# A change to a kernel

A Trainium2 kernel in Tile. Each change is traced through the code before it is run; then its result is given, and at the end why.

## The inputs

From the reference program:

~~~python
D_MODEL = 1024
BATCH = 1
SEQ = 2048
DEPTH = 2
CTX_LEN = 256
GRID_W = 64
HG_HEADS = 4
HG_DK = 64
HG_DV = 64
HG_W = HG_HEADS * HG_DV
MLA_HEADS = 4
MLA_NOPE = 128
MLA_ROPE = 64
MLA_DV = 128
MLA_Q_RANK = 256
MLA_KV_RANK = 128
MLA_QK = MLA_NOPE + MLA_ROPE
MLA_W = MLA_HEADS * MLA_DV
MLA_SCALE = MLA_QK ** -0.5
GLA_HEADS = 4
GLA_DK = 32
GLA_DV = 64
GLA_GATE_RANK = 16
GLA_TAU = 16.0
GLA_W = GLA_HEADS * GLA_DV
MIX_W = HG_W + MLA_W + GLA_W
CHUNK = 64
Q_BLOCK = 128
ROPE_BASE = 10000.0
ROPE_FREQS = MLA_ROPE // 4
NORM_EPS = 1e-6
FORGET_MIN = 1e-6
DEEPNORM_ALPHA = (2 * DEPTH) ** 0.25
DEEPNORM_BETA = (8 * DEPTH) ** -0.25
IN_SPLITS = (HG_HEADS * HG_DK, HG_HEADS * HG_DK, HG_HEADS * HG_DK, HG_W, HG_W,
             MLA_Q_RANK, MLA_KV_RANK, MLA_ROPE, MLA_W,
             GLA_HEADS * GLA_DK, GLA_HEADS * GLA_DK, GLA_W, GLA_GATE_RANK, GLA_GATE_RANK, GLA_W)
IN_W = sum(IN_SPLITS)
kernel_name = "hymba_hgrn2_mla_gla_prefix_trunk"
F32 = jnp.float32
def setup_inputs(seed: int = 0) -> dict:
    key = jax.random.key(seed)
    ks = jax.random.split(key, 19)
    def nrm(k, shape, s):
        return jax.random.normal(k, shape, F32) * s
    D = D_MODEL
    return {
        "x": nrm(ks[0], (BATCH, SEQ, D), 1.0),
        "c": nrm(ks[1], (BATCH, D), 1.0),
        "ctx": nrm(ks[2], (BATCH, CTX_LEN, D), 1.0),
        "c_ctx": nrm(ks[3], (D,), 1.0),
        "w_mod": nrm(ks[4], (DEPTH, D, 3 * D), 0.5 * D ** -0.5),
        "b_mod": nrm(ks[5], (DEPTH, 3 * D), 0.02),
        "w_in": nrm(ks[6], (DEPTH, D, IN_W), D ** -0.5),
        "w_out": nrm(ks[7], (DEPTH, MIX_W, D), DEEPNORM_BETA * MIX_W ** -0.5),
        "ln_g": 1.0 + nrm(ks[8], (DEPTH, D), 0.02),
        "ln_b": nrm(ks[9], (DEPTH, D), 0.02),
        "hg_lb_logits": nrm(ks[10], (DEPTH, 2, HG_HEADS * HG_DK), 0.5),
        "hg_norm_g": 1.0 + nrm(ks[11], (DEPTH, HG_DV), 0.02),
        "mla_q_norm_g": 1.0 + nrm(ks[12], (DEPTH, MLA_Q_RANK), 0.02),
        "mla_kv_norm_g": 1.0 + nrm(ks[13], (DEPTH, MLA_KV_RANK), 0.02),
        "mla_w_uq": nrm(ks[14], (DEPTH, MLA_Q_RANK, MLA_HEADS * MLA_QK), MLA_Q_RANK ** -0.5),
        "mla_w_ukv": nrm(ks[15], (DEPTH, MLA_KV_RANK, MLA_HEADS * (MLA_NOPE + MLA_DV)),
                          MLA_KV_RANK ** -0.5),
        "gla_w_a2": nrm(ks[16], (DEPTH, 2, GLA_GATE_RANK, GLA_HEADS * GLA_DK),
                         GLA_GATE_RANK ** -0.5),
        "gla_b_a": nrm(ks[17], (DEPTH, 2, GLA_HEADS * GLA_DK), 0.1),
        "gla_norm_g": 1.0 + nrm(ks[18], (DEPTH, GLA_DV), 0.02),
    }
def setup_inputs(seed=0):
    import zlib
    import numpy as np
    out = dict(_drawn_inputs(seed))
    spreads = {}
    factors = {'ctx': 8.0,
     'c_ctx': 8.0,
     'b_mod': 8.0,
     'hg_lb_logits': 8.0,
     'hg_norm_g': 8.0,
     'mla_q_norm_g': 8.0,
     'mla_kv_norm_g': 8.0,
     'mla_w_uq': 8.0,
     'mla_w_ukv': 3.131,
     'gla_w_a2': 6.224,
     'gla_b_a': 8.0,
     'gla_norm_g': 8.0}
    for name, (base, spread) in spreads.items():
        noise = np.random.default_rng([zlib.crc32(name.encode()), seed]).standard_normal(out[name].shape)
        drawn = base * np.exp(spread * noise) if base else spread * noise
        out[name] = __import__('jax').numpy.asarray(drawn.astype(out[name].dtype))
    for name, factor in factors.items():
        out[name] = (out[name] * factor).astype(out[name].dtype)
    return out
~~~

## The kernel

This version passes the check below. Parts that the changes do not touch are left out, as marked.

~~~python
from contextlib import ExitStack
import concourse.bass as bass
import concourse.tile as tile
from concourse import mybir
from concourse.masks import make_identity
F32 = mybir.dt.float32
F32R = mybir.dt.float32r
U8 = mybir.dt.uint8
AF = mybir.ActivationFunctionType
ALU = mybir.AluOpType
AX = mybir.AxisListType
PSUM = bass.MemoryType.PSUM
DRAM = bass.MemoryType.DRAM
P = 128
D = 1024
KD = D // P
CTX = 256
NCT = CTX // P
DEPTH = 2
TCOLS = 1024
NCOLS = 2016
ALPHA = float((2 * DEPTH) ** 0.25)
# ... lines 23 to 29 stand in the diff
        pd[1] = parts
    return bass.AP(ap.tensor, ap.offset + offset, [pd] + [list(d) for d in dims])
class Route:
    def __init__(self, make, *groups):
# ... lines 34 to 38 left out
    def tile(self, shape, dtype, tag=None, bufs=1, name=None):
        return self.pools[tag or name].tile(shape, dtype, tag=tag or name, bufs=bufs, name=name)
class Trunk:
    def __init__(self, ctx, tc, io, nlat):
        self.tc = tc
        self.nc = tc.nc
        self.io = io
# ... lines 46 to 51 stand in the diff
        self.constants()
    def pool(self, ctx, psum=False):
        self.npool += 1
        kw = dict(space=PSUM) if psum else {}
        return ctx.enter_context(self.tc.tile_pool(name=f"pool{self.npool}", bufs=1, reuse_waits="tile", **kw))
    def split(self, hi, lo, src, hi_eng="act", lo_eng="dve"):
        nc = self.nc
        if hi_eng == "act":
            nc.scalar.copy(hi, src)
        else:
            nc.vector.tensor_copy(hi, src)
        if lo_eng == "pool":
            nc.gpsimd.tensor_tensor(lo, src, hi, op=ALU.subtract)
        else:
            nc.vector.tensor_tensor(lo, src, hi, op=ALU.subtract)
    def rsqrt(self, pool, v, n, name):
        r = pool.tile([P, n], F32, tag=name, name=name)
        self.nc.gpsimd.tensor_tensor(r, v, self.mhalf[:, :n], op=ALU.pow)
        return r
    def constants(self):
# ... lines 72 to 83 stand in the diff
            nc.sync.dma_start(out=mf, in_=io["lmask"])
            nc.vector.tensor_copy(self.mask, mf)
    def scratch(self, l):
        d, c, nt = self.dpool, self.cpool, self.nt
        S = {}
# ... lines 89 to 102 stand in the diff
        nc, io, c = self.nc, self.io, self.cpool
        cs = c.tile([P, 2, KD], F32, name="cs")
        nc.sync.dma_start(out=cs[:, 0], in_=io["c"][0].rearrange("(k p) -> p k", p=P))
        nc.sync.dma_start(out=cs[:, 1], in_=io["c_ctx"].rearrange("(k p) -> p k", p=P))
        self.sc = c.tile([P, KD, 2], F32, name="sc")
        nc.scalar.activation(self.sc.rearrange("p k i -> p i k"), cs, AF.Sigmoid)
        nc.vector.tensor_mul(self.sc, self.sc, cs.rearrange("p i k -> p k i"))
    def mod_first(self, S, R, ps, first):
        nc, io = self.nc, self.io
        pm = [ps.tile([2, 512], F32, tag="pj", bufs=4, name="pm") for _ in range(4)]
# ... lines 113 to 121 left out
        row = R.tile([2, 2 * D], F32, tag="srow", name="mrow")
        pt = ps.tile([P, 2 * KD, 2], F32, tag="tz", name="pmt")
# ... lines 124 to 186 left out
        lb = c.tile([P, 4], F32, name="lb")
        nc.vector.tensor_tensor(lb, lg[:, 0], lg[:, 1], op=ALU.add)
        nc.vector.tensor_tensor(lb, lb, lg[:, 0], op=ALU.subtract)
        nc.vector.tensor_scalar(lb, lb, 0.0, 1.0, op0=ALU.max, op1=ALU.min)
        oml = c.tile([P, 4], F32, name="oml")
# ... lines 192 to 295 left out
    GROUPS = ([(TCOLS + 1536, 224), (TCOLS + 1760, 256)] + [(256 * g, 256) for g in range(4)]
              + [(TCOLS + 256 * g, 256) for g in range(6)])
    NGROUP = len(GROUPS)
    def group_weights(self, l, R, g, first=False):
        nc = self.nc
        c0, n = self.GROUPS[g]
# ... lines 302 to 310 left out
    def normed_pair(self, l, S, R, ps, pr, plain=False):
# ... lines 312 to 317 left out
            st = R.tile([P, 2, 6], F32, tag="st", bufs=2, name="st")
            for i in range(2):
                nc.vector.bn_stats(st[:, i, :], xt[:, i * 512:(i + 1) * 512])
            mv = R.tile([P, 2], F32, tag="mv", bufs=2, name="mv")
# ... lines 322 to 348 left out
    def split_pair(self, R, hf, hi_eng="dve"):
# ... lines 350 to 355 left out
    def group(self, l, S, R, ps, g, w, h, pairs):
        nc = self.nc
        c0, n = self.GROUPS[g]
        skip = l == DEPTH - 1 and (g in (1, 2) or g > 7)
        def natural(pr):
            pj = ps.tile([P, 2, 256], F32, tag="pj", bufs=4, name="pj")
            for j in range(2):
                tk = slice(j * P, (j + 1) * P)
                for k in range(KD):
                    for a, b in ((0, 0), (0, 1), (1, 0)):
                        nc.tensor.matmul(pj[:, j, :n], h[pr][a][:, k, tk], w[b][:, k, :n],
                                         start=(k == 0 and a + b == 0), stop=(k == KD - 1 and a == 1))
            return pj
        def transposed(pr):
            pj = ps.tile([P, 2, 256], F32, tag="pj", bufs=4, name="pj")
            for j in range(2):
                cs = slice(j * P, (j + 1) * P)
                for k in range(KD):
                    for a, b in ((0, 0), (1, 0), (0, 1)):
                        nc.tensor.matmul(pj[:, j, :], w[b][:, k, cs], h[pr][a][:, k, :],
                                         start=(k == 0 and a + b == 0), stop=(k == KD - 1 and b == 1))
# ... lines 377 to 391 stand in the diff
            elif g == 1:
# ... lines 393 to 425 stand in the diff
                    nc.vector.tensor_copy(o, pj)
                else:
                    nc.scalar.activation(o, pj, AF.Silu)
                    if g < 10:
                        gc = S["gcat"][:, (g - 8) * 256:(g - 7) * 256]
                        nc.vector.tensor_tensor(o, o, gc.unsqueeze(1).to_broadcast([P, 2, 256]), op=ALU.mult)
                dst = S["nat"][pr * 256:pr * 256 + 256, (g - 6) * 256:(g - 5) * 256]
                nc.sync.dma_start(out=dst.rearrange("(j p) n -> p j n", p=P), in_=o)
            yield
        if g == 0:
            self.gla_decay(S, R, xs, pairs)
    def rope(self, pool, out, src, t, per_tile):
# ... lines 438 to 446 left out
        ta = pool.tile([P, 4, 64], F32, tag="ropa", name="ropa")
        tb = pool.tile([P, 4, 64], F32, tag="ropb", name="ropb")
# ... lines 449 to 460 left out
        ss = pool.tile([P, 2], F32, tag="ss", bufs=2, name="ss")
# ... lines 462 to 465 left out
    def key_latents(self, S, pp, ps, pj, pr, xs):
# ... lines 467 to 485 left out
        pt = ps.tile([P, 4, P], F32, tag="tr", bufs=2, name="ptl")
# ... lines 487 to 491 left out
        tt = pp.tile([P, 4, P], F32, tag="ltt", bufs=2, name="ltt")
# ... lines 493 to 499 left out
        tk = slice(pr * 256, pr * 256 + 256)
        nc.sync.dma_start(out=S["kT"][:, :, tk], in_=tt.rearrange("p (c j) n -> p c (j n)", c=2))
        nc.sync.dma_start(out=S["kN"][:, t:t + 2, :], in_=cn)
    def query_latents(self, S, pp, ps, pj, pr):
# ... lines 504 to 509 left out
        pt = ps.tile([P, 2, 2, P], F32, tag="tr", bufs=2, name="ptl")
        for b in range(2):
            for j in range(2):
                nc.tensor.transpose(pt[:, b, j, :], cn[:, j, b * P:(b + 1) * P], self.ident)
        tt = pp.tile([P, 2, 256], F32, tag="ltt", bufs=2, name="ltt")
        nc.scalar.copy(tt, pt.rearrange("p b j n -> p b (j n)"))
        nc.sync.dma_start(out=S["cqT"][:, :, pr * 256:pr * 256 + 256], in_=tt)
    def gla_decay(self, S, pp, xs, pairs):
        nc = self.nc
        n = len(pairs)
        for d in range(2):
            x = xs[:, d, :n, :]
            a = pp.tile([P, 3, 256], F32, tag="gab", name="gab")[:, :n, :]
            nc.vector.scalar_tensor_tensor(out=a, in0=x, scalar=-1.0, in1=x, op0=ALU.mult, op1=ALU.max)
            nc.scalar.activation(a, a, AF.Exp, scale=-1.0)
# ... lines 525 to 734 stand in the diff
        cq = ap.tile([P, 2, 256], F32, tag="cq", bufs=2, name="cq")
        nc.sync.dma_start(out=cq, in_=S["cqT"][:, :, t * P:t * P + 256])
        ch = ap.tile([P, 2, 256], F32R, tag="cqh", name="cqh")
        cl = ap.tile([P, 2, 256], F32R, tag="cql", name="cql")
        self.split(ch, cl, cq)
        G["qh"], G["ql"] = [], []
        for hp in range(2):
            qh = ap.tile([P, 2, 256], F32R, tag="qh", bufs=4, name="qh")
            ql = ap.tile([P, 2, 256], F32R, tag="ql", bufs=4, name="ql")
            pq = aps.tile([P, 2, 256], F32, tag="mi", name="pq")
# ... lines 745 to 755 left out
        for j in range(2):
            pr = aps.tile([P, 256], F32, tag="mi", name="pr")
            tk = slice(j * P, (j + 1) * P)
# ... lines 759 to 764 left out
            src = pr.rearrange("p (h f) -> p h f", h=4)
# ... lines 766 to 770 left out
            pt = aps.tile([P, 4, P], F32, tag="mi", name="ptq")
            for h in range(4):
                nc.tensor.transpose(pt[:, h, :], qn[:, h].rearrange("p i f -> p (i f)"), self.ident)
            rh = ap.tile([P, 4, P], F32R, tag="rh", bufs=3, name="rh")
            rl = ap.tile([P, 4, P], F32R, tag="rl", bufs=3, name="rl")
            self.split(rh, rl, pt)
            G["rh"].append(rh)
            G["rl"].append(rl)
        return G
    def attend(self, S, K, ap, aps, G, t, j):
        nc = self.nc
        nk = CTX if t < NCT else self.nt
        nch = nk // P
        tk = slice(j * P, (j + 1) * P)
        mg = ap.tile([P, 512], F32, tag="mg", bufs=2, name="mg")
        nc.sync.dma_start(out=mg, in_=S["nat"][t * P:(t + 1) * P, 1024:1536])
        ym = ap.tile([P, 512], F32, tag="ym", bufs=2, name="ym")
        for hp in range(2):
            pexp, rinv = [], []
            for i in range(2):
                h = 2 * hp + i
                sx = ap.tile([P, self.nt], F32, tag="sx", bufs=3, name="sx")
                mx = ap.tile([P, 8], F32, tag="mx", bufs=2, name="mx")
                nb = 0
                for s in range(0, nk, 512):
                    n = min(512, nk - s)
                    pss = aps.tile([P, 512], F32, tag="s", bufs=2, name="pss")
                    ks = slice(s, s + n)
                    nc.tensor.matmul(pss[:, :n], G["qh"][hp][:, i, tk], K["cth"][:, ks], start=True, stop=False)
                    nc.tensor.matmul(pss[:, :n], G["qh"][hp][:, i, tk], K["ctl"][:, ks], start=False, stop=False)
                    nc.tensor.matmul(pss[:, :n], G["ql"][hp][:, i, tk], K["cth"][:, ks], start=False, stop=False)
                    nc.tensor.matmul(pss[:, :n], G["rh"][j][:, h, :], K["ks"][:, ks], start=False, stop=False)
                    nc.tensor.matmul(pss[:, :n], G["rl"][j][:, h, :], K["ks"][:, ks], start=False, stop=True)
# ... lines 804 to 806 left out
                nm = ap.tile([P, 1], F32, tag="nm", bufs=2, name="nm")
# ... lines 808 to 829 left out
                pt = aps.tile([P, 2, 2, P], F32, tag="pt", bufs=2, name="ptp")
# ... lines 831 to 842 left out
            po = aps.tile([P, 2, P], F32, tag="mi", name="poa")
# ... lines 844 to 852 left out
    def mix(self, l, S):
        nc = self.nc
        with ExitStack() as ctx:
            rp = self.pool(ctx)
# ... lines 857 to 859 left out
            with self.tc.high_priority(offset=self.AHEAD):
                K = {nm: ap.tile([P, self.nt], F32R, name=nm) for nm in ("cth", "ctl", "ks", "cnh", "cnl")}
                src = (S["kT"][:, 0, :], S["kT"][:, 1, :], S["kN"].rearrange("p t n -> p (t n)"))
# ... lines 863 to 865 left out
                for i in range(3):
                    if i == 1:
                        G = self.query_group(S, ap, ps, order[0])
                    for s in range(0, self.nt, 512):
                        n = min(512, self.nt - s)
                        ks = slice(s, s + n)
                        w = ap.tile([P, 512], F32, tag="cq", bufs=2, name="kraw")[:, :n]
                        (nc.scalar if i % 2 else nc.sync).dma_start(out=w, in_=src[i][:, ks])
                        if i == 1:
                            nc.scalar.copy(K["ks"][:, ks], w)
                            nc.vector.tensor_tensor(K["ks"][64:128, ks], w[64:128, :], K["ks"][64:128, ks],
                                                    op=ALU.subtract)
# ... lines 878 to 886 stand in the diff
                    for j in range(2):
                        if j == 1 and i + 1 < len(order):
                            nxt = self.query_group(S, ap, ps, order[i + 1])
                        yield from self.attend(S, K, ap, ps, G, t + j, j)
                    G = nxt
            def recurrence():
# ... lines 893 to 908 stand in the diff
            for _ in att:
                pass
    def output(self, l, S):
        nc, io = self.nc, self.io
        last = l == DEPTH - 1
        with ExitStack() as ctx:
# ... lines 915 to 925 left out
            src = io["w_out"][l].rearrange("(k p) n -> p k n", p=P)
            for k in range(KD):
                w = R.tile([P, D], F32, tag="yt", bufs=2, name="woraw")
                nc.sync.dma_start(out=w, in_=src[:, k, :])
                for i, ws in enumerate((wh, wl)):
                    tag, n = ("woa", 11) if 2 * k + i < 11 else ("wob", 5)
                    ws.append(R.tile([P, D], F32R, tag=tag, bufs=n, name="wo"))
# ... lines 933 to 951 left out
            for t in tiles:
# ... lines 953 to 961 left out
                for n in range(2):
                    cs = slice(n * 512, (n + 1) * 512)
# ... lines 964 to 972 left out
                mv = R.tile([P, 2], F32, tag="mvo", bufs=2, name="mvo")
                nc.vector.bn_aggr(mv, st)
                ve = R.tile([P, 1], F32, tag="veo", bufs=2, name="veo")
                nc.vector.tensor_scalar(ve, mv[:, 1:2], EPS, None, op0=ALU.add)
                rs = self.rsqrt(R, ve, 1, "rso")
                dst = io["out"][0][(t - NCT) * P:(t - NCT + 1) * P, :] if last else self.xs_next[rows, :]
                parts = 2 if last and t == tiles[-1] else 1
                zs = [slice(i * D // parts, (i + 1) * D // parts) for i in range(parts)]
                for cs in zs:
                    nc.vector.scalar_tensor_tensor(out=z[:, cs], in0=z[:, cs], scalar=mv[:, 0:1], in1=lng[:, cs],
                                                   op0=ALU.subtract, op1=ALU.mult)
                for cs in zs:
                    nc.vector.scalar_tensor_tensor(out=z[:, cs], in0=z[:, cs], scalar=rs, in1=lnb[:, cs],
                                                   op0=ALU.mult, op1=ALU.add)
                    nc.sync.dma_start(out=dst[:, cs], in_=z[:, cs])
    AHEAD = 600
# ... lines 989 to 995 stand in the diff
        S = [self.scratch(l) for l in range(DEPTH)]
        self.silu_columns()
        for l in range(DEPTH):
            self.project(l, S[l], S[1] if l == 0 else None)
            self.mix(l, S[l])
            if l < DEPTH - 1:
                self.xs_next = self.dpool.tile([self.nt, D], F32, name=f"xs{l}")
            self.output(l, S[l])
            if l < DEPTH - 1:
                self.xs = self.xs_next
def host_arrays(i):
# ... lines 1007 to 1012 left out
    col = {n: np.arange(cuts[j], cuts[j + 1]) for j, n in enumerate(names)}
    def heads(a, b):
        r = []
        for e in range(2):
            for s in range(4):
                h, src = (2 * s + e, a) if s < 2 else (2 * e + s - 2, b)
# ... lines 1019 to 1028 left out
    lb = g["hg_lb_logits"].reshape(depth, 2, 2, 128)
# ... lines 1030 to 1034 left out
    cs, sn = np.cos(ang).astype(f), np.sin(ang).astype(f)
    j = np.arange(64)
    masks = []
    for lv in range(6):
        c = 1 << lv
        same = (j[:, None] // (2 * c)) == (j[None, :] // (2 * c))
        masks.append(same & ((j[:, None] // c) != (j[None, :] // c)))
    mask = np.stack(masks, 1).astype(np.float32)
# ... lines 1043 to 1061 left out
def build(nc, arrays, nlat):
    io = {}
    for name, a in arrays.items():
        io[name] = nc.dram_tensor(f"in_{name}_dram", a.shape, mybir.dt.from_np(a.dtype), kind="ExternalInput").ap()
    io["out"] = nc.dram_tensor("out_0_dram", (1, nlat, D), F32, kind="ExternalOutput").ap()
# ... lines 1067 to 1076 left out
~~~

## The check

Each version is built for the chip and then run in the instruction-level simulator with its race detector on. The run must end, and the outputs must be finite and agree with the reference within bounds. A version can fail by a data race, a semaphore race, a deadlock, NaN or inf, wrong values, a read of memory that it has not written, or a refusal by the build. The simulator fills memory that was never written with NaN and refuses most reads of bytes that still belong to an earlier tile. Tile gives a tile its slot at its first write; tiles of one tag take their slots in the order in which the code first writes them, while other ready work may be reordered; a deadlock over slots is found when the kernel is built.

## Change 1, to the kernel above

~~~diff
--- before.py
+++ after.py
@@ -23,7 +23,8 @@
 SCALE = float(192.0 ** -0.5)
 EPS = 1e-6
 FMIN = 1e-6
-SEG = 128
+SEG = 256
+NCH = SEG // 64
 def view(ap, offset, dims, parts=None):
     pd = list(ap.ap[0])
     if parts is not None:
@@ -46,6 +47,7 @@
         self.nlat = nlat
         self.nt = CTX + nlat
         self.ntiles = self.nt // P
+        self.npairs = self.ntiles // 2
         self.cpool = ctx.enter_context(tc.tile_pool(name="cpool", bufs=1))
         self.npool = 0
         self.dpool = ctx.enter_context(tc.tile_pool(name="dpool", bufs=1, space=DRAM))
@@ -72,12 +74,8 @@
         nc, io, c = self.nc, self.io, self.cpool
         self.ident = c.tile([P, P], F32, name="ident")
         make_identity(nc, self.ident)
-        self.mhalf = c.tile([P, 8], F32, name="mhalf")
+        self.mhalf = c.tile([P, 16], F32, name="mhalf")
         nc.vector.memset(self.mhalf, -0.5)
-        self.hm = c.tile([P, 2], F32, name="hm")
-        for r in range(4):
-            for i in range(2):
-                nc.vector.memset(self.hm[32 * r:32 * r + 32, i:i + 1], float(32.0 ** -0.5) if r % 2 == i else 0.0)
         self.mask = c.tile([P, 6, 64], U8, name="mask")
         with self.tc.tile_pool(name="cm", bufs=1) as cm:
             mf = cm.tile([P, 6, 64], F32, name="mf")
@@ -89,14 +87,14 @@
         S["scT"] = c.tile([P, KD, 2], F32, name=f"scT{l}")
         S["shT"] = c.tile([P, KD, 2], F32, name=f"shT{l}")
         S["gate"] = d.tile([2, D], F32, name=f"gate{l}")
-        S["F"] = d.tile([P, self.ntiles, 2, 3, SEG], F32, name=f"dF{l}")
-        S["K"] = d.tile([P, self.ntiles, 2, 3, SEG], F32, name=f"dK{l}")
-        S["Q"] = d.tile([P, self.ntiles, 4 * SEG], F32, name=f"dQ{l}")
+        S["F"] = d.tile([P, self.npairs, 2, 3, SEG], F32, name=f"dF{l}")
+        S["K"] = d.tile([P, self.npairs, 2, 3, SEG], F32, name=f"dK{l}")
+        S["Q"] = d.tile([P, self.npairs, 3, SEG], F32, name=f"dQ{l}")
         S["nat"] = d.tile([nt, 1536], F32, name=f"dnat{l}")
         S["cqT"] = d.tile([P, 2, nt], F32, name=f"dcq{l}")
         S["kT"] = d.tile([P, 2, nt], F32, name=f"dkT{l}")
         S["kN"] = d.tile([P, self.ntiles, P], F32, name=f"dkN{l}")
-        S["sb"] = d.tile([P, self.ntiles, 2, 3, 64], F32, name=f"dsb{l}")
+        S["sb"] = d.tile([P, self.npairs, NCH, 3, 64], F32, name=f"dsb{l}")
         S["y"] = d.tile([nt, D], F32, name=f"dy{l}")
         return S
     def silu_columns(self):
@@ -377,15 +375,12 @@
             return pj
         def stage():
             return R.tile([P, 2, 256], F32, tag="stg", bufs=4, name="stg")
-        def by_tile(o):
-            return o.rearrange("p j (b n) -> p b j n", b=2)
         if g == 0:
             xs = R.tile([P, 2, 3, 256], F32, tag="gxs", name="gxs")
         for i, pr in enumerate(pairs):
             if skip and 2 * pr < NCT:
                 yield
                 continue
-            tt = slice(2 * pr, 2 * pr + 2)
             pj = transposed(pr) if 2 <= g < 6 else natural(pr)
             if g == 0:
                 self.key_latents(S, R, ps, pj, pr, xs[:, :, i, :])
@@ -393,33 +388,29 @@
                 self.query_latents(S, R, ps, pj, pr)
             elif g == 2:
                 o = stage()
-                nc.scalar.activation(by_tile(o), pj.rearrange("p b (j n) -> p b j n", j=2), AF.Silu)
-                nc.sync.dma_start(out=S["Q"][:, tt, 0:2 * SEG], in_=o)
+                nc.scalar.activation(o, pj, AF.Silu)
+                nc.sync.dma_start(out=S["Q"][:, pr, 0:2, :], in_=o)
             elif g < 5:
                 d = g - 3
-                o, o2 = stage(), stage()
-                src = pj.rearrange("p b (j n) -> p b j n", j=2)
-                nc.scalar.activation(by_tile(o), src, AF.Sigmoid)
-                nc.scalar.activation(by_tile(o2), src, AF.Sigmoid, scale=-1.0)
+                f, k = stage(), stage()
+                nc.scalar.activation(f, pj, AF.Sigmoid)
+                nc.scalar.activation(k, pj, AF.Sigmoid, scale=-1.0)
                 if l > 0:
                     for b in range(2):
                         col = 2 * d + b
-                        f, k = by_tile(o)[:, b], by_tile(o2)[:, b]
-                        nc.vector.tensor_scalar(f, f, S["oml"][:, col:col + 1], S["lb"][:, col:col + 1],
+                        nc.vector.tensor_scalar(f[:, b], f[:, b], S["oml"][:, col:col + 1], S["lb"][:, col:col + 1],
                                                 op0=ALU.mult, op1=ALU.add)
-                        nc.vector.tensor_scalar(k, k, S["oml"][:, col:col + 1], None, op0=ALU.mult)
-                nc.vector.tensor_scalar(o, o, FMIN, None, op0=ALU.max)
-                for nm, src in (("F", o), ("K", o2)):
-                    nc.sync.dma_start(out=S[nm][:, tt, d, 0:2, :].rearrange("p j b n -> p j (b n)"), in_=src)
+                        nc.vector.tensor_scalar(k[:, b], k[:, b], S["oml"][:, col:col + 1], None, op0=ALU.mult)
+                nc.vector.tensor_scalar(f, f, FMIN, None, op0=ALU.max)
+                for nm, src in (("F", f), ("K", k)):
+                    nc.sync.dma_start(out=S[nm][:, pr, 1 - d, 0:2, :], in_=src)
             elif g == 5:
-                o, o2 = stage(), stage()
-                for i in range(2):
-                    nc.scalar.mul(view(o[:], 64 * i, [[SEG, 4], [1, 64]]),
-                                  pj[:, 0].rearrange("p (c n) -> p c n", n=64), self.hm[:, i:i + 1])
-                nc.sync.dma_start(out=S["Q"][:, tt, 2 * SEG:4 * SEG], in_=o)
-                nc.scalar.copy(o2[:, 1], pj[:, 1])
+                o = stage()
+                nc.scalar.mul(o[:, 0], pj[:, 0], float(32.0 ** -0.5))
+                nc.scalar.copy(o[:, 1], pj[:, 1])
+                nc.sync.dma_start(out=S["Q"][:, pr, 2, :], in_=o[:, 0])
                 for d in range(2):
-                    nc.sync.dma_start(out=S["K"][:, tt, d, 2, :], in_=o2[:, 1].rearrange("p (j n) -> p j n", j=2))
+                    nc.sync.dma_start(out=S["K"][:, pr, d, 2, :], in_=o[:, 1])
             else:
                 o = stage()
                 if g < 8:
@@ -525,210 +516,207 @@
             nc.scalar.activation(a, a, AF.Ln, bias=1.0)
             nc.vector.scalar_tensor_tensor(out=a, in0=x, scalar=0.0, in1=a, op0=ALU.min, op1=ALU.subtract)
             nc.scalar.activation(a, a, AF.Exp, scale=1.0 / 16.0)
-            dst = S["F"][:, 2 * pairs[0]:2 * pairs[-1] + 2, d, 2, :]
-            nc.sync.dma_start(out=dst, in_=a.rearrange("p i (j n) -> p (i j) n", j=2))
+            nc.sync.dma_start(out=S["F"][:, pairs[0]:pairs[-1] + 1, 1 - d, 2, :], in_=a)
     def head_rows(self, h):
         e, s = divmod(h, 4)
         if s < 2:
             return slice(s * P + 64 * e, s * P + 64 * e + 64), slice(64 * e, 64 * e + 64), s, h
         r = 64 * e + 32 * (s - 2)
         return slice(2 * P + r, 2 * P + r + 32), slice(r, r + 32), 2, h
-    def chunk_products(self, rp, rps, kT, vt, name):
-        nc = self.nc
-        pk = rps.tile([P, 3, P], F32, tag="mi", name="pk")
+    def chunk_products(self, rp, rps, kT, vt):
+        nc = self.nc
+        kn = rp.tile([P, 2, 3 * P], F32, tag="km", bufs=2, name="kn")
+        for j in range(2):
+            pk = rps.tile([P, 3, P], F32, tag="mi", name="pk")
+            for b in range(3):
+                nc.tensor.transpose(pk[:, b, :], kT[:, b, j * P:(j + 1) * P], self.ident)
+            nc.scalar.copy(kn[:, j], pk.rearrange("p b n -> p (b n)"))
+        pu = rps.tile([P, 2, 512], F32, tag="R", name="pu")
+        for j in range(2):
+            for s in range(4):
+                for e, c in ((0, 0), (1, 1), (1, 0), (0, 1)):
+                    ksl, rows, blk, vb = self.head_rows(4 * e + s)
+                    cs = slice(64 * c, 64 * c + 64)
+                    o = 192 * j + 64 * blk
+                    nc.tensor.matmul(pu[rows, c, o:o + 64], kn[cs, j, ksl], vt[cs, j, vb * 64:vb * 64 + 64],
+                                     start=True, stop=True, tile_position=(64 * c, rows.start))
+        return pu[:, :, 0:384].rearrange("p c (j n) -> p c j n", j=2)
+    def advance(self, to, st, tt, ch, pu):
         for b in range(3):
-            nc.tensor.transpose(pk[:, b, :], kT[:, b, :], self.ident)
-        kn = rp.tile([P, 3 * P], F32, tag="kn", bufs=2, name="kn")
-        nc.scalar.copy(kn, pk.rearrange("p b n -> p (b n)"))
-        pu = [rps.tile([P, 192], F32, tag="R", bufs=2, name=name) for _ in range(2)]
-        for s in range(4):
-            for e, c in ((0, 0), (1, 1), (1, 0), (0, 1)):
-                ksl, rows, blk, vb = self.head_rows(4 * e + s)
-                cs = slice(64 * c, 64 * c + 64)
-                nc.tensor.matmul(pu[c][rows, blk * 64:blk * 64 + 64], kn[cs, ksl],
-                                 vt[cs, vb * 64:vb * 64 + 64], start=True, stop=True,
-                                 tile_position=(64 * c, rows.start))
-        return pu
+            self.nc.vector.scalar_tensor_tensor(
+                out=to[:, b, :], in0=st[:, b, :], scalar=tt[:, b, ch:ch + 1],
+                in1=pu[:, ch % 2, ch // 2, b * 64:b * 64 + 64], op0=ALU.mult, op1=ALU.add)
+    def pair_rows(self, nat, p, c0, c1):
+        return nat[p * SEG:(p + 1) * SEG, c0:c1].rearrange("(j p) n -> p j n", p=P)
     def back_states(self, S, rp, rps):
         nc = self.nc
-        st = rp.tile([P, 2, 3, 64], F32, tag="sbt", bufs=2, name="stb")
-        nc.vector.memset(st[:, 1], 0.0)
-        for t in list(range(NCT))[::-1] + list(range(NCT, self.ntiles))[::-1]:
-            tk = slice(t * P, (t + 1) * P)
-            f = rp.tile([P, 1 + 3 * SEG], F32, tag="fa", bufs=2, name="bf")
+        st = rp.tile([P, 3, 64], F32, tag="sc", bufs=2, name="stc")
+        nc.vector.memset(st, 0.0)
+        L3 = 3 * SEG
+        ncp = NCT // 2
+        for p in list(range(ncp))[::-1] + list(range(ncp, self.npairs))[::-1]:
+            f = rp.tile([P, 1 + L3], F32, tag="fa", name="bf")
             nc.gpsimd.memset(f[:, 0:1], 0.0)
-            nc.sync.dma_start(out=f[:, 1:].rearrange("p (b n) -> p b n", b=3), in_=S["F"][:, t, 1])
-            k = rp.tile([P, 3, SEG], F32, tag="ka", bufs=2, name="bk")
-            nc.sync.dma_start(out=k, in_=S["K"][:, t, 1])
-            vt = rp.tile([P, 512], F32, tag="vg", bufs=2, name="bv")
-            nc.sync.dma_start(out=vt, in_=S["nat"][tk, 0:512])
-            pe = rp.tile([P, 3 * SEG], F32, tag="qa", name="bpe")
-            nc.vector.tensor_tensor_scan(pe, f[:, 0:3 * SEG], self.reset, 0.0, op0=ALU.mult, op1=ALU.max)
-            tt = rp.tile([P, 3, SEG // 64], F32, tag="btt", bufs=2, name="btt")
-            last = [[SEG, 3], [64, SEG // 64]]
+            nc.sync.dma_start(out=f[:, 1:].rearrange("p (b n) -> p b n", b=3), in_=S["F"][:, p, 0])
+            k = rp.tile([P, 3, SEG], F32, tag="ka", name="bk")
+            nc.sync.dma_start(out=k, in_=S["K"][:, p, 0])
+            vt = rp.tile([P, 2, 512], F32, tag="vg", name="bv")
+            nc.sync.dma_start(out=vt, in_=self.pair_rows(S["nat"], p, 0, 512))
+            pe = rp.tile([P, L3], F32, tag="qa", name="bpe")
+            for b in range(3):
+                bs = slice(b * SEG, (b + 1) * SEG)
+                nc.vector.tensor_tensor_scan(pe[:, bs], f[:, bs], self.reset, 0.0, op0=ALU.mult, op1=ALU.max)
+            tt = rp.tile([P, 3, NCH], F32, tag="btt", bufs=2, name="btt")
+            last = [[SEG, 3], [64, NCH]]
             nc.vector.tensor_tensor(tt, view(pe[:], 63, last), view(f[:], 64, last), op=ALU.mult)
             kf = k.rearrange("p b n -> p (b n)")
             nc.vector.tensor_tensor(kf, kf, pe, op=ALU.mult)
-            pu = self.chunk_products(rp, rps, k, vt, "pub")
-            nxt = rp.tile([P, 2, 3, 64], F32, tag="sbt", bufs=2, name="stb")
-            for c, to in ((1, st[:, 0]), (0, nxt[:, 1])):
-                for b in range(3):
-                    nc.vector.scalar_tensor_tensor(
-                        out=to[:, b, :], in0=st[:, 1, b, :] if c else st[:, 0, b, :], scalar=tt[:, b, c:c + 1],
-                        in1=pu[c][:, b * 64:b * 64 + 64], op0=ALU.mult, op1=ALU.add)
-            nc.sync.dma_start(out=S["sb"][:, t], in_=st)
-            st = nxt
-            yield
+            pu = self.chunk_products(rp, rps, k, vt)
+            sb = rp.tile([P, NCH, 3, 64], F32, tag="sbt", bufs=2, name="stb")
+            nc.scalar.copy(sb[:, NCH - 1], st)
+            for ch in range(NCH)[::-1]:
+                to = sb[:, ch - 1] if ch else rp.tile([P, 3, 64], F32, tag="sc", bufs=2, name="stc")
+                self.advance(to, sb[:, ch], tt, ch, pu)
+            st = to
+            nc.sync.dma_start(out=S["sb"][:, p], in_=sb)
+            yield 1.0
     def recur(self, l, S, rp, rps):
         nc = self.nc
         L3 = 3 * SEG
-        L4 = 4 * SEG
-        st = rp.tile([P, 3, 64], F32, tag="sf", bufs=4, name="stf")
+        st = rp.tile([P, 3, 64], F32, tag="sc", bufs=2, name="stc")
         nc.vector.memset(st, 0.0)
-        for t in range(self.ntiles):
-            tk = slice(t * P, (t + 1) * P)
-            need = l < DEPTH - 1 or t >= NCT
-            fa = rp.tile([P, 2, 3, SEG], F32, tag="fa", bufs=2, name="fa")
-            nc.sync.dma_start(out=fa, in_=S["F"][:, t])
-            ka = rp.tile([P, 2, 3, SEG], F32, tag="ka", bufs=2, name="ka")
-            nc.sync.dma_start(out=ka, in_=S["K"][:, t])
-            vt = rp.tile([P, 1024], F32, tag="vg", bufs=2, name="vg")
+        for p in range(self.npairs):
+            need = l < DEPTH - 1 or p >= NCT // 2
+            fa = rp.tile([P, 2, 3, SEG], F32, tag="fa", name="fa")
+            nc.sync.dma_start(out=fa, in_=S["F"][:, p])
+            ka = rp.tile([P, 2, 3, SEG], F32, tag="ka", name="ka")
+            nc.sync.dma_start(out=ka, in_=S["K"][:, p])
             nv = 1024 if need else 512
-            nc.sync.dma_start(out=vt[:, :nv], in_=S["nat"][tk, 0:nv])
+            vt = rp.tile([P, 2, 1024], F32, tag="vg", name="vg")
+            nc.sync.dma_start(out=vt[:, :, :nv], in_=self.pair_rows(S["nat"], p, 0, nv))
+            acc = None
             if need:
-                qs = rp.tile([P, L4], F32, tag="qs", bufs=2, name="qs")
-                nc.sync.dma_start(out=qs, in_=S["Q"][:, t])
-                sbt = rp.tile([P, 2, 3, 64], F32, tag="sbt", bufs=2, name="sbt")
-                nc.sync.dma_start(out=sbt, in_=S["sb"][:, t])
-                qa = rp.tile([P, 2, L4], F32, tag="qa", name="qa")
-                for d in range(2):
-                    nc.vector.tensor_tensor(qa[:, 1 - d, 0:2 * SEG], qs[:, 0:2 * SEG],
-                                            fa[:, d, 0:2, :].rearrange("p b n -> p (b n)"), op=ALU.mult)
-                    pat = [[SEG, 2], [64, 2], [1, 64]]
-                    nc.vector.tensor_tensor(view(qa[:, 1 - d], 2 * SEG, pat), view(qs[:], 2 * SEG, pat),
-                                            view(fa[:, d, 2], 0, [[64, 2], [0, 2], [1, 64]]), op=ALU.mult)
+                qs = rp.tile([P, 3, SEG], F32, tag="qs", name="qs")
+                nc.sync.dma_start(out=qs, in_=S["Q"][:, p])
+                sbt = rp.tile([P, NCH, 3, 64], F32, tag="sbt", bufs=2, name="sbt")
+                nc.sync.dma_start(out=sbt, in_=S["sb"][:, p])
+                v2 = rp.tile([P, 2, 256], F32, tag="v2", name="v2")
+                src = self.pair_rows(S["nat"], p, 256, 512)
+                for x in range(2):
+                    nc.sync.dma_start(out=v2[64 * x:64 * x + 64], in_=src[64 - 64 * x:128 - 64 * x])
+                qa = rp.tile([P, 2, L3], F32, tag="qa", name="qa")
+                nc.vector.tensor_tensor(qa, qs.rearrange("p b n -> p (b n)").unsqueeze(1).to_broadcast([P, 2, L3]),
+                                        fa.rearrange("p d b n -> p d (b n)"), op=ALU.mult)
                 ksum = rp.tile([P, 3, SEG], F32, tag="km", bufs=2, name="ksum")
                 nc.vector.tensor_tensor(ksum, ka[:, 0], ka[:, 1], op=ALU.add)
-                acc = rp.tile([P, 512], F32, tag="acc", bufs=2, name="acc")
-                v2 = rp.tile([P, 2, 256], F32, tag="v2", bufs=2, name="v2")
-                for e in range(2):
-                    nc.sync.dma_start(out=v2[64 * e:64 * e + 64],
-                                      in_=S["nat"][tk, 256 * e:256 * e + 256].rearrange("(c j) n -> j c n", c=2))
+                acc = rp.tile([P, 2, 512], F32, tag="acc", name="acc")
+                self.level_scores(rps, ksum, qs, 1, -1, acc)
+                yield 2.5 / 8
             ta = fa
-            for lv in range(-1, 6):
-                c = 1 if lv < 0 else 1 << lv
-                if need:
-                    if lv < 0:
-                        km = ksum
-                    else:
-                        km = rp.tile([P, 3, SEG], F32, tag="km", bufs=2, name="km")
-                        nc.scalar.copy(km.rearrange("p b (a d c) -> p (b a) d c", d=2, c=c),
-                                       view(ka[:], 0, [[2 * c, L3 // (2 * c)], [L3 + c, 2], [1, c]]))
-                    self.level_scores(rps, km, qs if lv < 0 else qa, c, lv, acc)
-                if lv < 0:
-                    continue
+            for lv in range(6):
+                c = 1 << lv
                 nb = L3 // (2 * c)
                 lt = L3 // c
                 kap, tap = ka[:], ta[:]
+                if need:
+                    km = rp.tile([P, 3, SEG], F32, tag="km", bufs=2, name="km")
+                    for d in range(2):
+                        blk = [[2 * c, nb], [1, c]]
+                        nc.scalar.copy(view(km[:], c * d, blk), view(kap, L3 - d * (L3 - c), blk))
+                    self.level_scores(rps, km, qa, c, lv, acc)
                 if lv < 5 and need:
-                    kv = view(kap, 0, [[2 * c, nb], [L3 + c, 2], [1, c]])
-                    nc.vector.tensor_tensor(kv, kv, view(tap, 1, [[2, nb], [lt - 1, 2], [0, c]]), op=ALU.mult)
+                    kv = view(kap, c, [[2 * c, nb], [L3 - c, 2], [1, c]])
+                    nc.vector.tensor_tensor(kv, kv, view(tap, 0, [[2, nb], [lt + 1, 2], [0, c]]), op=ALU.mult)
                 else:
-                    kv = view(kap, 0, [[2 * c, nb], [1, c]])
-                    nc.vector.tensor_tensor(kv, kv, view(tap, 1, [[2, nb], [0, c]]), op=ALU.mult)
+                    kv = view(kap, L3, [[2 * c, nb], [1, c]])
+                    nc.vector.tensor_tensor(kv, kv, view(tap, lt + 1, [[2, nb], [0, c]]), op=ALU.mult)
                 if need:
-                    qap = qa[:]
-                    nq = SEG // (2 * c)
-                    for d in range(2):
-                        q0 = d * (L4 + c)
-                        tb = lt + 1 if d == 0 else 0
-                        qv = view(qap, q0, [[2 * c, 2 * nq], [1, c]])
-                        nc.vector.tensor_tensor(qv, qv, view(tap, tb, [[2, 2 * nq], [0, c]]), op=ALU.mult)
-                        q0, tb = q0 + 2 * SEG, tb + 2 * (SEG // c)
-                        if c == 1:
-                            parts = [(0, [SEG, 2], [64, 2], [2, 32], 0, [64, 2], [0, 2], [2, 32])]
-                        elif c == 32:
-                            parts = [(0, [SEG, 2], [64, 2], [1, 32], 0, [2, 2], [0, 2], [0, 32])]
-                        else:
-                            parts = [(SEG * i, [64, 2], [2 * c, 32 // c], [1, c],
-                                      (64 // c) * i, [0, 2], [2, 32 // c], [0, c]) for i in range(2)]
-                        for pt in parts:
-                            qv = view(qap, q0 + pt[0], pt[1:4])
-                            nc.vector.tensor_tensor(qv, qv, view(tap, tb + pt[4], pt[5:8]), op=ALU.mult)
-                tn = rp.tile([P, 2, 3, SEG // (2 * c)], F32, tag=f"t{lv}", name=f"t{lv}")
-                nc.vector.tensor_tensor(tn.rearrange("p d b n -> p (d b n)"), view(tap, 0, [[2, 2 * nb]]),
-                                        view(tap, 1, [[2, 2 * nb]]), op=ALU.mult)
+                    qv = view(qa[:], 0, [[2 * c, nb], [L3 + c, 2], [1, c]])
+                    nc.vector.tensor_tensor(qv, qv, view(tap, 1, [[2, nb], [lt - 1, 2], [0, c]]), op=ALU.mult)
+                tn = rp.tile([P, 1024] if lv == 0 else [P, 2 * nb], F32, tag=f"t{lv}", name=f"t{lv}")[:, :2 * nb]
+                nc.vector.tensor_tensor(tn, view(tap, 0, [[2, 2 * nb]]), view(tap, 1, [[2, 2 * nb]]), op=ALU.mult)
                 ta = tn
-            pu = self.chunk_products(rp, rps, ka[:, 0], vt, "puf")
-            sts = []
-            for c in range(2):
-                sts.append(st)
-                nst = rp.tile([P, 3, 64], F32, tag="sf", bufs=4, name="stf")
-                for b in range(3):
-                    nc.vector.scalar_tensor_tensor(
-                        out=nst[:, b, :], in0=st[:, b, :], scalar=ta[:, 0, b, c:c + 1],
-                        in1=pu[c][:, b * 64:b * 64 + 64], op0=ALU.mult, op1=ALU.add)
-                st = nst
+                if need:
+                    yield 2.5 / 8
+            ta = ta.rearrange("p (d b n) -> p d b n", d=2, b=3)
+            pu = self.chunk_products(rp, rps, ka[:, 1], vt)
+            sf = rp.tile([P, NCH - 1, 3, 64], F32, tag="sf", name="stf")
+            sts = [st]
+            for ch in range(NCH):
+                to = sf[:, ch] if ch + 1 < NCH else rp.tile([P, 3, 64], F32, tag="sc", bufs=2, name="stc")
+                self.advance(to, sts[-1], ta[:, 1], ch, pu)
+                sts.append(to)
+            st = sts[-1]
             if need:
-                self.chunk_outputs(S, rp, rps, t, acc, qa, v2, vt, sbt, sts)
-            yield
+                self.chunk_outputs(S, rp, rps, p, acc, qa, v2, vt, sbt, sts)
+            yield 2.5 / 8 if need else 2.5
+    QUADS = ((0, 0), (1, 0), (0, 1), (1, 1))
+    def slot_rows(self, e, sl):
+        if sl < 2:
+            return slice(64 * e, 64 * e + 64), sl
+        r = 64 * e + 32 * (sl - 2)
+        return slice(r, r + 32), 2
     def level_scores(self, rps, km, q, c, lv, acc):
         nc = self.nc
-        pa = rps.tile([P, 512], F32, tag="R", bufs=2, name="pa")
-        for sl in range(3):
-            n = 128 if sl == 2 else 64
-            for ch in range(2):
-                tk = ch * 64
-                o = sl * SEG + ch * n
-                po = ch * 256 + sl * 64
-                for e in range(2):
-                    rows = slice(64 * e, 64 * e + 64)
+        pa = rps.tile([P, 2, 512], F32, tag="R", name="pa")
+        for j in range(2):
+            for sl in range(4):
+                for e, ch in self.QUADS:
+                    if sl > 1:
+                        ch = ch ^ (sl - 2)
+                    x = e ^ ch
+                    rows, b = self.slot_rows(e, sl)
+                    o = 128 * j + 64 * ch
                     if lv < 0:
-                        mv = q[rows, o:o + n]
+                        mv = q[rows, b, o:o + 64]
                     else:
-                        mv = view(q[rows], o, [[2 * c, n // (2 * c)], [4 * SEG + c, 2], [1, c]])
-                    nc.tensor.matmul(pa[rows, po:po + n], km[rows, sl, tk:tk + 64], mv, start=True, stop=True,
-                                     tile_position=(64 * e, 64 * e))
+                        mv = view(q[rows], b * SEG + o, [[2 * c, 32 // c], [3 * SEG + c, 2], [1, c]])
+                    po = 256 * j + 64 * sl
+                    nc.tensor.matmul(pa[64 * x:64 * x + 64, e, po:po + 64], km[rows, b, o:o + 64], mv,
+                                     start=True, stop=True, tile_position=(rows.start, 64 * x))
         if lv < 0:
             nc.scalar.copy(acc, pa)
         else:
-            nc.vector.copy_predicated(acc.rearrange("p (s i) -> p s i", i=64),
-                                      self.mask[:, lv, :].unsqueeze(1).to_broadcast([P, 8, 64]),
-                                      pa.rearrange("p (s i) -> p s i", i=64))
-    def chunk_outputs(self, S, rp, rps, t, acc, qa, v2, vt, sbt, sts):
-        nc = self.nc
-        po = [rps.tile([P, 256], F32, tag="R", bufs=2, name="po") for _ in range(2)]
-        quads = ((0, 0), (1, 1), (1, 0), (0, 1))
-        for sl in range(4):
-            for e, c in quads:
-                rows = slice(64 * e, 64 * e + 64)
-                nc.tensor.matmul(po[e][64 * c:64 * c + 64, sl * 64:sl * 64 + 64],
-                                 acc[rows, c * 256 + sl * 64:c * 256 + sl * 64 + 64],
-                                 v2[rows, c, sl * 64:sl * 64 + 64], start=(sl == 0), stop=False,
-                                 skip_group_check=True, tile_position=(64 * e, 64 * c))
-        for sl in range(4):
-            b = min(sl, 2)
-            for d in range(2):
-                for e, c in quads:
-                    rows = slice(64 * e, 64 * e + 64)
-                    o = sl * SEG + 64 * c if sl < 2 else 2 * SEG + SEG * c + 64 * (sl - 2)
-                    sv = sbt[rows, c, b, :] if d == 0 else sts[c][rows, b, :]
-                    nc.tensor.matmul(po[e][64 * c:64 * c + 64, sl * 64:sl * 64 + 64], qa[rows, d, o:o + 64], sv,
-                                     start=False, stop=(d == 1 and sl == 3), skip_group_check=True,
-                                     tile_position=(64 * e, 64 * c))
-        o = rp.tile([P, 512], F32, tag="o", bufs=2, name="o")
-        for e in range(2):
-            nc.scalar.copy(o[:, e * 256:e * 256 + 256], po[e])
-        sq = rp.tile([P, 512], F32, tag="sq", name="sq")
-        nc.scalar.activation(sq, o, AF.Square)
-        ss = rp.tile([P, 8], F32, tag="rss", bufs=2, name="rss")
+            nc.vector.copy_predicated(acc.rearrange("p e (s i) -> p (e s) i", i=64),
+                                      self.mask[:, lv, :].unsqueeze(1).to_broadcast([P, 16, 64]),
+                                      pa.rearrange("p e (s i) -> p (e s) i", i=64))
+    def chunk_outputs(self, S, rp, rps, p, acc, qa, v2, vt, sbt, sts):
+        nc = self.nc
+        po = rps.tile([P, 2, 512], F32, tag="R", name="po")
+        for j in range(2):
+            for sl in range(4):
+                for e, c in self.QUADS:
+                    x = slice(64 * (e ^ c), 64 * (e ^ c) + 64)
+                    o = 256 * j + 64 * sl
+                    v = v2 if e else vt
+                    nc.tensor.matmul(po[64 * c:64 * c + 64, e, o:o + 64], acc[x, e, o:o + 64],
+                                     v[x, j, sl * 64:sl * 64 + 64], start=(j == 0 and sl == 0), stop=False,
+                                     skip_group_check=True, tile_position=(x.start, 64 * c))
+        for j in range(2):
+            for sl in range(4):
+                for d in range(2):
+                    for e, c in self.QUADS:
+                        rows, b = self.slot_rows(e, sl)
+                        o = b * SEG + 128 * j + 64 * c
+                        ch = 2 * j + c
+                        sv = sbt[rows, ch, b, :] if d == 0 else sts[ch][rows, b, :]
+                        oo = 256 * j + 64 * sl
+                        nc.tensor.matmul(po[64 * c:64 * c + 64, e, oo:oo + 64], qa[rows, d, o:o + 64], sv,
+                                         start=False, stop=(d == 1 and sl == 3 and j == 1), skip_group_check=True,
+                                         tile_position=(rows.start, 64 * c))
+        o = rp.tile([P, 2, 512], F32, tag="acc", name="o")
+        nc.scalar.copy(o.rearrange("p j (e n) -> p e j n", e=2), po.rearrange("p e (j n) -> p e j n", j=2))
+        sq = rp.tile([P, 1024], F32, tag="t0", name="sq")
+        of = o.rearrange("p j n -> p (j n)")
+        nc.scalar.activation(sq, of, AF.Square)
+        ss = rp.tile([P, 16], F32, tag="rss", name="rss")
         nc.vector.tensor_reduce(ss, sq.rearrange("p (h d) -> p h d", d=64), axis=AX.X, op=ALU.add)
         nc.vector.tensor_scalar(ss, ss, 1.0 / 64, EPS, op0=ALU.mult, op1=ALU.add)
-        r = self.rsqrt(rp, ss, 8, "rrs")
-        o3 = o.rearrange("p (h d) -> p h d", d=64)
-        nc.vector.tensor_tensor(o3, o3, r.unsqueeze(2).to_broadcast([P, 8, 64]), op=ALU.mult)
-        nc.vector.tensor_mul(o, o, vt[:, 512:1024])
-        nc.sync.dma_start(out=S["y"][t * P:(t + 1) * P, 0:512], in_=o)
+        r = self.rsqrt(rp, ss, 16, "rrs")
+        o3 = of.rearrange("p (h d) -> p h d", d=64)
+        nc.vector.tensor_tensor(o3, o3, r.unsqueeze(2).to_broadcast([P, 16, 64]), op=ALU.mult)
+        nc.vector.tensor_mul(o, o, vt[:, :, 512:1024])
+        nc.sync.dma_start(out=self.pair_rows(S["y"], p, 0, 512), in_=o)
     def query_group(self, S, ap, aps, t):
         nc = self.nc
         G = {}
@@ -878,9 +866,9 @@
                         else:
                             hi, lo = ("cth", "ctl") if i == 0 else ("cnh", "cnl")
                             self.split(K[hi][:, ks], K[lo][:, ks], w)
-            self.reset = rp.tile([P, 3 * SEG], F32, name="reset")
+            self.reset = rp.tile([P, SEG], F32, name="reset")
             nc.gpsimd.memset(self.reset, 0.0)
-            nc.gpsimd.memset(view(self.reset[:], 0, [[64, 3 * SEG // 64]]), 1.0)
+            nc.gpsimd.memset(view(self.reset[:], 0, [[64, NCH]]), 1.0)
             def attention(G):
                 for i, t in enumerate(order):
                     nxt = None
@@ -893,16 +881,17 @@
                 yield from self.back_states(S, rp, ps)
                 yield from self.recur(l, S, rp, ps)
             att, rec = attention(G), recurrence()
-            total = self.ntiles * (1 + self.PACE)
+            total = self.npairs * 3.5
             cost = [(self.CHEAP if t == 0 else 1.0) for t in order for _ in range(4)]
             end = max(sum(cost) - self.LEAD, 1.0)
-            steps, done, spent = 0, 0.0, 0.0
+            done, spent = 0.0, 0.0
             for c in cost:
                 spent += c
-                while steps < 2 * self.ntiles and done < spent * total / end:
-                    next(rec, None)
-                    done += 1 if steps < self.ntiles else self.PACE
-                    steps += 1
+                while done < spent * total / end:
+                    w = next(rec, None)
+                    if w is None:
+                        break
+                    done += w
                 next(att, None)
             for _ in rec:
                 pass
@@ -989,7 +978,6 @@
     LEAD = 2
     WHEN = 2
     CHEAP = 0.3
-    PACE = 2.5
     EARLY = 1000
     def run(self):
         self.xs = None
~~~

### Trace

1. Hunks in order.
- `SEG` 128→256, `NCH`=4, `npairs`=18//2=9.
- `mhalf` widens to 16; `hm` is removed.
- DRAM `F`, `K`, `Q`, `sb` are indexed by pair.
- `group`: `by_tile` and `tt` go; `F`/`K` are stored at slot `1 - d`; g==5 scales by an immediate; `gla_decay` also stores at `1 - d`.
- `chunk_products`: `kn` moves to tag "km"; `pu` is one [P,2,512] tile, tag "R", bufs 1.
- New `advance` and `pair_rows`; `back_states` and `recur` run per pair, with tags "sc", "sf", "sbt", single-buffered "fa", "ka", "vg", "qa", "qs", "acc", "t0".
- `level_scores`: 32-row tiles for GLA heads; `pa` is [P,2,512].
- `chunk_outputs`: `po` is [P,2,512]; `o` takes tag "acc", `sq` takes "t0".
- `reset` shrinks to `SEG`; pacing uses yielded weights.

2. Direction slots. Slot 1 is now forward, slot 0 backward. `back_states` reads `S["F"][:, p, 0]`, and `recur` uses `ka[:, 1]` and `ta[:, 1]`. The old `qa[:, 1 - d]` held backward at index 0; the new `qa` = qs × `fa` does too. GLA keys fill both slots. These agree.

3. Level views, L3=768. `km` copy: d=0 writes the first half of each block from offset 768 (slot 1); d=1 writes the second half from 768−(768−c)=c (slot 0). `kv` offset c, step L3−c: backward second halves times T index 0 (even, slot 0), then forward first halves at 768 times T index lt+1 (odd, slot 1). `qv`: slot 0 first halves × T[1]; slot 1 second halves × T[1+lt−1=lt]. These are the old products with the slots swapped. At lv=5, nb=6 and `tn` has 12 entries = 2×3×2? With c=32, nb=768/64=12, so the count is 24 = 2×3×4 = d×b×NCH, which corrects that figure.

4. Scan and states. Each of three scans takes `f[:, bs]`, one element behind the data; `reset` is 1 at columns 0, 64, 128, 192, so max restores 1 at chunk starts given factors ≤ 1. The last `view(f, 64, last)` index is 512+192+64=768, inside 769 columns. `advance` reads `pu[:, ch % 2, ch // 2]`, where c is the half and j the tile, so ch=2j+c; columns 0:384 are all written (blk 0..2, rows 0..127 over the heads). The chain `sb[3]`→`sb[2]`→`sb[1]`→`sb[0]`→new "sc" tile is written before each read.

5. Slot cycles? "sc" has 2 slots: in `recur`, `sts[0]` lives until `chunk_outputs`, and the new tile takes the other slot. "acc": `o` is first written by the copy from `po`, after the matmuls that read `acc`, and none of them needs `o`. "t0": the lv=0 `tn` is last read at lv=1, ahead of `sq`. "R": `pa`, `pu`, `po` follow each other, each reader independent of the next tile. "km": `kn` needs only an earlier `km` released by its matmuls. No cycle forms.

6. PSUM space. "R" was 2 × one bank; it is now 1 × 4096 bytes = 2 banks. The total is unchanged. SBUF: "fa", "ka" stay 6 KiB, "vg" 8, "acc" 4; "qa" shrinks 8→6, "o" and "sq" vanish, "km" and "sbt" double. The net change is small, and the pool total cannot be formed from the printed lines.

7. `chunk_products` banks. Bank = c, row tile = 64c, so each bank has one row tile, as the two old `pu[c]` tiles had. No two row tiles meet.

8. `level_scores` banks. The old code wrote one bank from row tiles 0 and 64, each into its own partitions 64e. The new output is `pa[64x:64x+64, e]`, bank e, `tile_position=(rows.start, 64 * x)`. For sl<2 the row tile is 64e, one per bank. For j=0, as (row tile, bank, partitions):
- sl=2, rows 64e..64e+32: (0, b0, 0:64), (64, b1, 64:128), (0, b0, 64:128), (64, b1, 0:64).
- sl=3, ch flipped, rows 64e+32..: (32, b0, 64:128), (96, b1, 0:64), (32, b0, 0:64), (96, b1, 64:128).
The third matmul of sl=2 (row tile 0) and the first of sl=3 (row tile 32) both write bank 0, partitions 64:128, two instructions apart. The instruction between them uses row tile 64, column tile 0, disjoint from both.

9. Does anything order that pair? Both write the same tile on TensorE, at columns 128:192 and 192:256, so no data dependence joins them. Tile gives two TensorE writes queue order only, and this is not enough across row tiles of one tiling mode in one bank × quadrant. The Trainium skill, "TensorE: Matmul & The Clock Gate", states that matmuls on distinct row groups run concurrently, starting about 4 ns apart; in-order start and end does not prevent overlap. The Trainium skill, "PSUM — Partial Sum Buffer", states that different row tiles of one tiling mode writing one bank × quadrant collide, and that software must synchronise them. Both matmuls here are 32-row by 64-column tiles, the same mode. The flip `ch ^ (sl - 2)` does not separate them: with QUADS ending on ch=1, the flip sends sl=3's first e=0 matmul to x=1, the half sl=2's last e=0 matmul used. No wait lies between. This is a bank conflict in the first `level_scores(..., -1, acc)` call of layer 0, p=0.

10. `chunk_outputs`, first loop. Output `po[64c.., e]`, row tile x=64(e^c): bank 0 partitions 0:64 always come from row tile 0, partitions 64:128 from row tile 64; each bank × quadrant has one row tile. `start` is set on the four first matmuls, each clearing its own bank × quadrants; later columns overwrite on clear bits, then the second loop adds. `v2` swaps the partition halves, matching x for e=1. The values close.

11. `chunk_outputs`, second loop. Row tile is `rows.start`. At sl=2, d=1 the quads give (0, b0, 0:64), (64, b1, 0:64), (0, b0, 64:128), (64, b1, 64:128); sl=3, d=0 gives (32, b0, 0:64) and onward. Row tile 32 writes bank 0, partitions 0:64, four instructions after row tile 0 did; the old code kept 64-row slices with `hm` masking and one row tile per `po[e]` in this loop. The same hazard recurs, later in program order.

12. Remaining items. `rsqrt(rp, ss, 16)` reads `mhalf[:, :16]`, fully set. With `need` false, `vt[:, :, :512]` covers vb×64 up to 512, and `Q` of pair 0 in the last layer is not read. Weights: 9×1.0 + 9×(8×2.5/8) = 31.5 = 9×3.5. The `o` copy maps bank e, half j to columns e×256 of tile j, as the old layout. Partition start 96 is a legal row tile.

13. Weighing. Indices, accumulation flags, slots and PSUM space close. The fault left is the unsynchronised write from row tiles 0 and 32 (and 64 and 96) into one bank × quadrant, first in `level_scores` at sl=2→3, again in `chunk_outputs`. It is present on every schedule, since TensorE's order among these matmuls carries no wait. An SBUF overflow at build is less likely. The forecast is a PSUM bank conflict reported as a data race.

Verdict before the run: it fails with a data race (chance of passing: 36 in 100).

### Result

The version failed with a data race.

~~~text
PsumBankConflict: PSUM bank conflict (core 0): PE WRITE(pa_11055) and the earlier PE WRITE(pa_11055) both use PSUM bank 1, partitions 64-95, and nothing orders them: the earlier instruction is PE instruction #7098 and engine PE is only synchronized with PE instructions through #7081. PSUM collision: two Tensor Engine matmuls from different row tiles (stationary operands at SBUF partitions 0 and 32, tiling mode 32x64) write the same PSUM bank quadrant (partitions 64-127 and 64-127) without ordering. The PE array runs different row tiles of one tiling mode concurrently; on trn2 this is NRT error 1004 (PSUM_COLLISION) at 4 or more fp32 columns per matmul and silently wrong sums at 1-2 columns.
Prior Instruction I-11066 :  PE Matmult out=[dt.float32@pa_11055_set+65664:[[1024, 64], [1, 64]]] in=[dt.float32@qs_11043_set+576:[[768, 32], [1, 64]], dt.float32@ksum_11052_set+576:[[768, 32], [1, 64]]] start_tensor_calc=True stop_tensor_calc=True tile_size=(32, 64) tile_position=(0, 64) 
Current Instruction I-11068 :  PE Matmult out=[dt.float32@pa_11055_set+65728:[[1024, 64], [1, 64]]] in=[dt.float32@qs_11043_set+25152:[[768, 32], [1, 64]], dt.float32@ksum_11052_set+25152:[[768, 32], [1, 64]]] start_tensor_calc=True stop_tensor_calc=True tile_size=(32, 64) tile_position=(32, 64) 
~~~

## Trying a fix

Steps 8, 9 and 11 found it: I-11066 is `sl=2`, row tile 0; I-11068 is `sl=3`, row tile 32. `chunk_outputs` also changes 64-row tiles between its loops at `c=1`. Each row-tile set needs its own `"R"` generation, separated by an evacuation wait.

~~~diff
--- before.py
+++ after.py
@@ -659,26 +659,27 @@
     def level_scores(self, rps, km, q, c, lv, acc):
         nc = self.nc
-        pa = rps.tile([P, 2, 512], F32, tag="R", name="pa")
-        for j in range(2):
-            for sl in range(4):
-                for e, ch in self.QUADS:
-                    if sl > 1:
-                        ch = ch ^ (sl - 2)
-                    x = e ^ ch
-                    rows, b = self.slot_rows(e, sl)
-                    o = 128 * j + 64 * ch
-                    if lv < 0:
-                        mv = q[rows, b, o:o + 64]
-                    else:
-                        mv = view(q[rows], b * SEG + o, [[2 * c, 32 // c], [3 * SEG + c, 2], [1, c]])
-                    po = 256 * j + 64 * sl
-                    nc.tensor.matmul(pa[64 * x:64 * x + 64, e, po:po + 64], km[rows, b, o:o + 64], mv,
-                                     start=True, stop=True, tile_position=(rows.start, 64 * x))
-        if lv < 0:
-            nc.scalar.copy(acc, pa)
-        else:
-            nc.vector.copy_predicated(acc.rearrange("p e (s i) -> p (e s) i", i=64),
-                                      self.mask[:, lv, :].unsqueeze(1).to_broadcast([P, 16, 64]),
-                                      pa.rearrange("p e (s i) -> p (e s) i", i=64))
+        for sls in ((0, 1, 2), (3,)):
+            pa = rps.tile([P, 2, 512], F32, tag="R", name="pa")
+            for j in range(2):
+                for sl in sls:
+                    for e, ch in self.QUADS:
+                        x = e ^ ch
+                        rows, b = self.slot_rows(e, sl)
+                        o = 128 * j + 64 * ch
+                        if lv < 0:
+                            mv = q[rows, b, o:o + 64]
+                        else:
+                            mv = view(q[rows], b * SEG + o, [[2 * c, 32 // c], [3 * SEG + c, 2], [1, c]])
+                        po = 128 * sl + 64 * j
+                        nc.tensor.matmul(pa[64 * x:64 * x + 64, e, po:po + 64], km[rows, b, o:o + 64], mv,
+                                         start=True, stop=True, tile_position=(rows.start, 64 * x))
+            cols = slice(128 * sls[0], 128 * sls[-1] + 128)
+            for e in range(2):
+                if lv < 0:
+                    nc.scalar.copy(acc[:, e, cols], pa[:, e, cols])
+                else:
+                    nc.vector.copy_predicated(acc[:, e, cols].rearrange("p (s i) -> p s i", i=64),
+                                              self.mask[:, lv, :].unsqueeze(1).to_broadcast([P, 2 * len(sls), 64]),
+                                              pa[:, e, cols].rearrange("p (s i) -> p s i", i=64))
     def chunk_outputs(self, S, rp, rps, p, acc, qa, v2, vt, sbt, sts):
         nc = self.nc
@@ -690,21 +691,29 @@
                     o = 256 * j + 64 * sl
                     v = v2 if e else vt
-                    nc.tensor.matmul(po[64 * c:64 * c + 64, e, o:o + 64], acc[x, e, o:o + 64],
-                                     v[x, j, sl * 64:sl * 64 + 64], start=(j == 0 and sl == 0), stop=False,
-                                     skip_group_check=True, tile_position=(x.start, 64 * c))
-        for j in range(2):
-            for sl in range(4):
-                for d in range(2):
-                    for e, c in self.QUADS:
-                        rows, b = self.slot_rows(e, sl)
-                        o = b * SEG + 128 * j + 64 * c
-                        ch = 2 * j + c
-                        sv = sbt[rows, ch, b, :] if d == 0 else sts[ch][rows, b, :]
-                        oo = 256 * j + 64 * sl
-                        nc.tensor.matmul(po[64 * c:64 * c + 64, e, oo:oo + 64], qa[rows, d, o:o + 64], sv,
-                                         start=False, stop=(d == 1 and sl == 3 and j == 1), skip_group_check=True,
-                                         tile_position=(rows.start, 64 * c))
+                    ao = 128 * sl + 64 * j
+                    nc.tensor.matmul(po[64 * c:64 * c + 64, e, o:o + 64], acc[x, e, ao:ao + 64],
+                                     v[x, j, sl * 64:sl * 64 + 64], start=True, stop=True,
+                                     tile_position=(x.start, 64 * c))
         o = rp.tile([P, 2, 512], F32, tag="acc", name="o")
-        nc.scalar.copy(o.rearrange("p j (e n) -> p e j n", e=2), po.rearrange("p e (j n) -> p e j n", j=2))
+        ov = o.rearrange("p j (e n) -> p e j n", e=2)
+        nc.scalar.copy(ov, po.rearrange("p e (j n) -> p e j n", j=2))
+        for sls in ((0, 1, 2), (3,)):
+            po = rps.tile([P, 2, 512], F32, tag="R", name="po")
+            for j in range(2):
+                for sl in sls:
+                    for d in range(2):
+                        for e, c in self.QUADS:
+                            rows, b = self.slot_rows(e, sl)
+                            qo = b * SEG + 128 * j + 64 * c
+                            ch = 2 * j + c
+                            sv = sbt[rows, ch, b, :] if d == 0 else sts[ch][rows, b, :]
+                            oo = 256 * j + 64 * sl
+                            nc.tensor.matmul(po[64 * c:64 * c + 64, e, oo:oo + 64], qa[rows, d, qo:qo + 64], sv,
+                                             start=(d == 0), stop=(d == 1), skip_group_check=True,
+                                             tile_position=(rows.start, 64 * c))
+            ns = slice(64 * sls[0], 64 * sls[-1] + 64)
+            osl = ov[:, :, :, ns]
+            psl = po.rearrange("p e (j n) -> p e j n", j=2)[:, :, :, ns]
+            nc.vector.tensor_tensor(osl, osl, psl, op=ALU.add)
         sq = rp.tile([P, 1024], F32, tag="t0", name="sq")
         of = o.rearrange("p j n -> p (j n)")
~~~

Within each `"R"` generation every bank and partition half now has one starting row; slot reuse waits for the ACT or DVE reader between sets. `acc` columns match on both sides, and state products start at `d == 0` and accumulate at `d == 1`. No tile bytes are added. The remaining risks are a conflict between 64-row and 32-row modes, four-dimensional slicing, and an unseen SBUF or value fault. Chance of passing: 72 in 100.

The patched version passed the check.

The pass confirms the patched version in simulation; it was not run on a chip. The patch cures the reported pair and mends `chunk_outputs` too; no run tested either hunk alone. Each `level_scores` call now takes two `"R"` tiles and `chunk_outputs` three, each waiting for the instructions that read the one before. The try's "needs its own `"R"` generation" is stricter than the rule: keeping row tiles in separate banks or quadrants would meet it too. That gives up overlap between head sets and the `ch ^ (sl - 2)` flip; the pairs, the 32-row tiles and the `hm` removal stay.

## Why change 1 failed

The deciding rule is in the message and in the Trainium skill, "PSUM — Partial Sum Buffer": different row tiles of one tiling mode must not write one bank × quadrant unsynchronised. At 64 columns a chip raises error 1004. The original kernel was protected by 64-row slices masked with `hm`.

The vendor guide that page quotes bars row tiles per bank, stricter than the quadrant; tiles 0 and 64 share banks, in different halves, in both the original and patched versions.

The trace in hindsight. Steps 8 and 9 decided it, naming the reported pair; their "bank 0" is the tile's first bank, physical bank 1.

Step 3's "nb=6 and `tn` has 12 entries" was false and corrected in place: nb=12, 24 entries. Step 6's claim that "qa" shrinks 8→6 is false: the old tile was 2×512×4 bytes = 4 KiB, single-buffered, so it grows 4→6.

Step 10 holds within its loop but misses the boundary: the first loop writes bank e=0, partitions 64:128, from row tile 64, and the second loop's sl=0 writes them from row tile 0 four instructions later. No message reported this or step 11's hazard, since the run stopped earlier; the patched version separates both.

The result settles the space doubt, since the build succeeded. No step that decided the verdict rested on left-out lines.

To carry over. When a change alters the row part of `tile_position` or regroups matmul outputs into PSUM banks, list row tile, tile size, bank and partitions for consecutive matmuls, across loop boundaries too. Two row tiles of one tiling mode on one bank × quadrant need a wait or an explicit drain, unless the operands go to one row tile or the outputs to separate banks or quadrants; disjoint columns are not enough.
